# A change to a kernel

A Trainium2 kernel in raw Bass. Each change is traced through the code before it is run; then its result is given, and at the end why.

## The inputs

From the reference program:

~~~python
D_MODEL = 1024
BATCH = 1
SEQ = 2048
DEPTH = 2
GRID_W = 64
CTX_LEN = 256
N_EVEN = (DEPTH + 1) // 2
N_ODD = DEPTH // 2
EPS = 1e-6
GLA_HEADS = 4
GLA_DK = 64
GLA_DV = 128
GLA_GATE_RANK = 16
GLA_TAU = 16.0
GLA_CHUNK = 64
MLA_HEADS = 4
MLA_Q_RANK = 256
MLA_KV_RANK = 128
MLA_NOPE = 128
MLA_ROPE = 64
MLA_V = 128
ROPE_BASE = 10000.0
Q_BLOCK = 128
FOURIER_GROUPS = 4
FOURIER_GW = D_MODEL // FOURIER_GROUPS
D_FF = 2816
N_EXPERTS = 8
TOP_K = 2
D_FF_EXPERT = 3584
IN_SPLITS = (GLA_HEADS * GLA_DK, GLA_HEADS * GLA_DK, GLA_HEADS * GLA_DV, GLA_GATE_RANK, GLA_GATE_RANK,
             GLA_HEADS * GLA_DV, MLA_Q_RANK, MLA_KV_RANK, MLA_ROPE)
D_IN = (2 * GLA_HEADS * GLA_DK + 2 * GLA_HEADS * GLA_DV + 2 * GLA_GATE_RANK
        + MLA_Q_RANK + MLA_KV_RANK + MLA_ROPE)
MIX_WIDTH = GLA_HEADS * GLA_DV + MLA_HEADS * MLA_V
kernel_name = "hybrid_gla_mla_fnet_moe_dit"
~~~

The reference program's inputs, by name, type and shape:

~~~text
x: float32 [1, 2048, 1024]
c: float32 [1, 1024]
ctx: float32 [1, 256, 1024]
c_ctx: float32 [1024]
w_mod: float32 [2, 1024, 6144]
b_mod: float32 [2, 6144]
g_mix_pre: float32 [2, 1024]
g_mix_post: float32 [2, 1024]
g_ffn_pre: float32 [2, 1024]
g_ffn_post: float32 [2, 1024]
e_w_in: float32 [1, 1024, 2016]
e_w_gate_f: float32 [1, 16, 256]
e_b_gate_f: float32 [1, 256]
e_w_gate_b: float32 [1, 16, 256]
e_b_gate_b: float32 [1, 256]
e_gla_norm: float32 [1, 128]
e_q_norm: float32 [1, 256]
e_w_uq: float32 [1, 256, 768]
e_kv_norm: float32 [1, 128]
e_w_ukv: float32 [1, 128, 1024]
e_w_o: float32 [1, 1024, 1024]
e_w1: float32 [1, 1024, 2816]
e_w3: float32 [1, 1024, 2816]
e_w2: float32 [1, 2816, 1024]
o_w_o: float32 [1, 1024, 1024]
o_w_router: float32 [1, 1024, 8]
o_w1: float32 [1, 8, 1024, 3584]
o_w3: float32 [1, 8, 1024, 3584]
o_w2: float32 [1, 8, 3584, 1024]
~~~

## The kernel

This version passes the check below. Parts that the changes do not touch are left out, as marked.

~~~python
from contextlib import ExitStack
import numpy as np
import concourse.bass as bass
from concourse import mybir
F32 = mybir.dt.float32
U32 = mybir.dt.uint32
I32 = mybir.dt.int32
ALU = mybir.AluOpType
ACT = mybir.ActivationFunctionType
AXX = mybir.AxisListType.X
P = 128
BANK = 512
# ... lines 13 to 16 left out
NT = SEQ // P
NC = CTX // P
NA = NT + NC
EPS = 1e-6
HEADS = 4
DK, DV = 64, 128
RANK = 16
QR, KVR, ROPE, NOPE = 256, 128, 64, 128
D_IN = 2016
COL_Q, COL_K, COL_V, COL_Z, COL_R, COL_CQ, COL_CKV, COL_KR = 0, 256, 512, 1024, 1056, 1568, 1824, 1952
GRID_W = 64
class Memory:
    def __init__(self, nc, ctx, name):
        self.nc, self.ctx, self.name = nc, ctx, name
        self.numbers = []
        ctx.callback(self.zero)
    def zero(self):
        self.numbers.sort()
        while self.numbers:
            first = self.numbers.pop(0)
            end = first + 1
            while self.numbers and self.numbers[0] == end:
                end += 1
                self.numbers.pop(0)
            self.nc.all_engine_barrier(sems_to_clear=range(first, end))
    def sbuf(self, name, shape, dt=F32):
        return self.ctx.enter_context(self.nc.sbuf_tensor(f"{self.name}_{name}", shape, dt))
    def psum(self, name, shape, dt=F32):
        return self.ctx.enter_context(self.nc.psum_tensor(f"{self.name}_{name}", shape, dt))
    def sem(self, name):
        handle = self.ctx.enter_context(self.nc.semaphore(f"{self.name}_{name}"))
        self.numbers.append(handle.num)
        return handle
    def software_sem(self, name):
        return self.nc.alloc_semaphore(f"{self.name}_{name}")
def rows(ap, t):
    return ap.rearrange("(t p) n -> t p n", p=P)[bass.ds(t, 1)].rearrange("a p n -> p (a n)")
def enter(nc, cc, w_mod, b_mod, g_mix_pre, g_ffn_pre, g_mix_post, g_ffn_post, src, w, dst, ident_d, cols_d, gate_d):
    NB = 4
    blocks = [(b * BANK, min(D_IN, (b + 1) * BANK)) for b in range(NB)]
    WIDE = 4 * BANK
    RING = 5
# ... lines 59 to 66 left out
        W = m.sbuf("w", [P, KD, D_IN])
        X = m.sbuf("x", [P, 2, D])
# ... lines 69 to 78 left out
        ident = m.sbuf("ident", [P, P])
# ... lines 80 to 87 left out
        stat = m.sbuf("stat", [P, 2, 4])
        eps = m.sbuf("eps", [P, 1])
        psM = m.psum("psM", [P, BANK])
        psX = m.psum("psX", [P, BANK])
        psT = m.psum("psT", [P, 2, BANK])
        psO = m.psum("psO", [P, NB, BANK])
        small_in, post_in, zeroed, consts_set = (m.sem(n) for n in ("small_in", "post_in", "zeroed", "consts_set"))
        w_in = [m.sem(f"w_in{b}") for b in range(NB)]
        x_in = [m.sem(f"x_in{s}") for s in range(2)]
        c_in = [m.sem(f"c_in{s}") for s in range(RING)]
        b_in = [m.sem(f"b_in{s}") for s in range(2)]
# ... lines 99 to 101 left out
        squared, rooted, inverted, xn_done, tr_done = (m.sem(n) for n in ("squared", "rooted", "inverted", "xn_done", "tr_done"))
# ... lines 103 to 105 left out
        block = ctx.enter_context(nc.Block())
# ... lines 107 to 159 left out
        def _(pool):
            pool.memset(SIL[:, :, :], 0.0).then_inc(zeroed, 1)
            pool.memset(O[:, :, 0:COL_K], 0.0)
            pool.memset(O[:, :, COL_R:COL_CKV], 0.0).then_inc(o_cleared, 1)
            for n in range(NA):
                pool.wait_ge(banks_a, 2 * n + 2)
                pool.wait_ge(banks_v, 2 * n + 2)
                pool.dma_start(rows(dst, n), O[:, n % 2]).then_inc(o_stored[n % 2], 16)
            for s in range(2):
                pool.wait_ge(o_stored[s], 16 * (NA // 2))
# ... lines 170 to 377 left out
def dense(nc, mix_d, w_o, x0_d, gate0, cols, w1, w3, w2, gate1, x1_d, x2_d, ident_d, HX, clear):
    F = w1.shape[2]
    FW = 2 * P
    FC = F // FW
    NB = SEQ // BANK
    TB = BANK // P
    HB = BANK // 2
    HK = KD // 2
    N = FC * NB
    RING = 3
# ... lines 388 to 393 left out
    with ExitStack() as ctx:
        m = Memory(nc, ctx, "de")
        BIG = m.sbuf("big", [P, NT, D])
# ... lines 397 to 399 left out
        G = m.sbuf("g", [P, D])
        ZERO = m.sbuf("zero", [P, D])
        ident = m.sbuf("ident", [P, P])
        mod = m.sbuf("mod", [P, 2, KD])
        stat = m.sbuf("stat", [P, 2, 6, NT])
        eps = m.sbuf("eps", [P, 1])
# ... lines 406 to 416 left out
        junk = BIG[:, 15]
# ... lines 418 to 420 left out
        const_in, ident_in, g1_in, eps_set = (m.sem(n) for n in ("const_in", "ident_in", "g1_in", "eps_set"))
# ... lines 422 to 438 left out
        block = ctx.enter_context(nc.Block())
# ... lines 440 to 636 left out
        def _(act):
# ... lines 638 to 643 left out
            def norm_o(n):
# ... lines 645 to 647 left out
                nc.scalar.activation(XN[n % 2].rearrange("p (h n) -> p h n", h=2), PS[:, o_bank(n):o_bank(n) + 2], ACT.Square,
                                     accum_out=stat[:, 0, 0, n:n + 1]).then_inc(sq_o, 1)
# ... lines 650 to 720 left out
        def _(dve):
# ... lines 722 to 760 left out
            def combine(u):
# ... lines 762 to 775 left out
                nc.vector.tensor_tensor(T[:, 2], PS[:, 3, 0:HB], T[:, 1], ALU.add).then_inc(comb, 1)
# ... lines 777 to 783 left out
                nc.vector.tensor_tensor(T[:, 1], PS[:, 1 - u % 2, 0:HB], T[:, 1], ALU.add).then_inc(comb, 1)
                nc.vector.tensor_tensor(T[:, 3], PS[:, 1 - u % 2, 0:HB], T[:, 2], ALU.add).then_inc(comb, 1)
# ... lines 786 to 790 left out
                nc.vector.tensor_tensor(T[:, 1], PS[:, 2, 0:HB], T[:, 1], ALU.add).then_inc(comb, 1)
# ... lines 792 to 795 left out
                nc.vector.tensor_tensor(T[:, 2], T[:, 2], PS[:, 3, 0:HB], ALU.subtract).then_inc(comb, 1)
# ... lines 797 to 811 left out
            def add_x(t):
                dve.wait_ge(root_y, t + 1)
                nc.vector.reciprocal(stat[:, 1, 2, t:t + 1], stat[:, 1, 1, t:t + 1]).then_inc(inv_y, 1)
                dve.wait_ge(inv_y, t + 1)
                nc.vector.scalar_tensor_tensor(YA[:, t], YA[:, t], stat[:, 1, 2, t:t + 1], G[:, :], ALU.mult, ALU.mult).then_inc(scaled, 1)
# ... lines 817 to 819 left out
            def norm_x(t):
                dve.wait_ge(root_x, t + 1)
                nc.vector.reciprocal(stat[:, 1, 5, t:t + 1], stat[:, 1, 4, t:t + 1]).then_inc(inv_x, 1)
# ... lines 823 to 859 left out
        def _(pool):
# ... lines 861 to 877 left out
            for u in range(2 * N):
                weight_sums(u)
                for t in range(2 * u, min(2 * u + 2, n_clear)):
# ... lines 881 to 997 stand in the diff
    groups = [(g, min(KT, g + 4)) for g in range(0, KT, 4)]
    NCH, NG = len(chunks), len(groups)
    SCALE = float(NOPE + ROPE) ** -0.5
    NB = SEQ // BANK
# ... lines 1002 to 1014 stand in the diff
        WQ = m.sbuf("wq", [P, 2, HEADS, KVR])
        WV = m.sbuf("wv", [P, HEADS, DV])
        ident = m.sbuf("ident", [P, P])
        QPA = m.sbuf("qpa", [P, HEADS, SEQ])
        QRA = m.sbuf("qra", [P, HEADS, SEQ])
# ... lines 1020 to 1036 stand in the diff
        qp_done, qp_out = m.sem("qp_done"), m.sem("qp_out")
        s_done = m.sem("s_done")
        c_max = m.sem("c_max")
# ... lines 1040 to 1045 left out
        t_out = m.sem("t_out")
        pv_done = m.sem("pv_done")
# ... lines 1048 to 1054 stand in the diff
        block = ctx.enter_context(nc.Block())
# ... lines 1056 to 1091 stand in the diff
        def _(pool):
# ... lines 1093 to 1099 stand in the diff
                nc.gpsimd.tensor_tensor(BT[:, s, 2], B22, B12, ALU.subtract).then_inc(bt_made, 1)
                pool.wait_ge(bt_made, 4 * i + 1)
                nc.gpsimd.tensor_tensor(BT[:, s, 1], B22, BT[:, s, 0], ALU.subtract).then_inc(bt_made, 1)
                pool.wait_ge(bt_made, 4 * i + 3)
# ... lines 1104 to 1122 stand in the diff
                b, h = n // HEADS, n % HEADS
# ... lines 1124 to 1140 stand in the diff
                if u:
                    pe.wait_ge(exp_done, (u - 1) * NCH + c + 1)
                nc.tensor.matmul(ps[:, c, 0:z - a], QPA[:, h, t * P:(t + 1) * P], ckvT[:, a:z], start=True, stop=False)
            def rotary(u, c):
                t, h = u // HEADS, u % HEADS
                a, z = chunks[c]
                half = slice(c % 2 * ROPE, (c % 2 + 1) * ROPE)
                nc.tensor.matmul(ps[:, c, 0:z - a], QRA[half, h, t * P:(t + 1) * P], krT[half, a:z], start=False, stop=True).then_inc(s_done, 1)
            def turn(u, j):
# ... lines 1150 to 1155 left out
                for q in range(a, z):
                    last = nc.tensor.transpose(ps[:, 5 + k % 2, (q - a) * P:(q - a + 1) * P], PM[:, u % 2, q * P:(q + 1) * P], ident[:, :])
# ... lines 1158 to 1179 left out
            pe.wait_ge(qp_out, NB * HEADS)
            pe.wait_ge(qr_both, 32 * NROPE)
            for u in range(NU + 4):
# ... lines 1183 to 1195 left out
                for j in range(2, NG):
                    if 1 <= u <= NU:
                        turn(u - 1, j)
# ... lines 1199 to 1211 stand in the diff
                    return
                act.wait_ge(pv_done, p + 1)
# ... lines 1214 to 1224 stand in the diff
                if u < NU:
                    s = u % 2
                    act.wait_ge(neg_max, u + 1)
                    for c, (a, z) in enumerate(chunks):
                        nc.scalar.activation(PM[:, s, a:z], ps[:, c, 0:z - a], ACT.Exp, bias=top[:, s, 1:2], scale=SCALE,
# ... lines 1230 to 1245 stand in the diff
                dve.wait_ge(t_done, u * NG + j + 1)
                if j == 0 and u % 2 == 0 and p >= 2:
                    dve.wait_ge(pv_done, p - 1)
                nc.vector.tensor_copy(PT[:, p % 2, a:z, u % 2], ps[:, 5 + (u * NG + j) % 2, 0:(z - a) * P].rearrange("p (k n) -> p k n", n=P)).then_inc(t_out, 1)
            def invert(u):
# ... lines 1251 to 1254 left out
                nc.vector.reciprocal(INV[:, u:u + 1], top[:, s, 2:3]).then_inc(inv_done, 1)
# ... lines 1256 to 1273 left out
def gla(nc, proj_d, w_gate, b_gate, cum_d, rest_d, mask_d, ident_d, g, mix_d):
    C = P // 2
    QK = HEADS * DK
    W = HEADS * DV
# ... lines 1278 to 1287 left out
    with ExitStack() as ctx:
        m = Memory(nc, ctx, "gl")
        X = m.sbuf("x", [P, 2, 2 * QK])
# ... lines 1291 to 1294 left out
        LA = m.sbuf("la", [P, 2, GT, 2 * QK])
# ... lines 1296 to 1303 left out
        S = m.sbuf("s", [P, 2 * NA, HEADS, DV])
        O = m.sbuf("o", [P, NT, W])
# ... lines 1306 to 1308 left out
        ident = m.sbuf("ident", [P, P])
        one = m.sbuf("one", [P, 1])
        eps = m.sbuf("eps", [P, 1])
        G = m.sbuf("g", [P, W])
        stat = m.sbuf("stat", [P, 3, NT, HEADS])
# ... lines 1314 to 1316 left out
        psT = m.psum("psT", [P, 2, BANK])
        psS = m.psum("psS", [P, 2, BANK])
        first_in, const_in, gates_in, mask_in, gain_in = (m.sem(n) for n in ("first_in", "const_in", "gates_in", "mask_in", "gain_in"))
        wg_zeroed, zeroed, ones_set = (m.sem(n) for n in ("wg_zeroed", "zeroed", "ones_set"))
        x_in = [m.sem(f"x_in{s}") for s in range(2)]
# ... lines 1322 to 1329 left out
        outer_done, summed, squared, silu = (m.sem(n) for n in ("outer_done", "summed", "squared", "silu"))
        rooted, inverted, gained, mixed, stored = (m.sem(n) for n in ("rooted", "inverted", "gained", "mixed", "stored"))
        block = ctx.enter_context(nc.Block())
        NR = 2 * GT
        R = LA[:, :, :, :].rearrange("p a t n -> p (a t) n")
# ... lines 1335 to 1338 left out
        def _(sp):
            sp.dma_start(ident[:, :], ident_d).then_inc(first_in, 16)
            sp.dma_start(ZA[:, :, :], proj_d[:, COL_Z:COL_R].rearrange("(t p) n -> p t n", p=P)).then_inc(first_in, 16)
# ... lines 1342 to 1374 left out
        def _(pe):
# ... lines 1376 to 1472 left out
            for i, t in enumerate(backward):
                ps = psS if i % 2 else psT
# ... lines 1475 to 1502 left out
            def take(t):
                act.wait_ge(ds_done, t + 1)
                b = slot_b(2 * t)
                nc.scalar.activation(S[0:C, 2 * t:2 * t + 2].rearrange("p c h v -> p c (h v)"), psS[0:C, :], ACT.Copy)
                nc.scalar.activation(S[C:P, b:b + 2].rearrange("p c h v -> p c (h v)"), psS[C:P, :], ACT.Copy).then_inc(ds_out, 1)
# ... lines 1508 to 1642 left out
        def _(pool):
            pool.memset(WG[:, :, :, :], 0.0).then_inc(wg_zeroed, 1)
            pool.memset(AF[:, :, :], 0.0)
            pool.memset(AB[:, :, :], 0.0).then_inc(zeroed, 1)
            for t in range(NA):
                pool.wait_ge(x_in[t % 2], 16 * (t // 2 + 1))
                pool.wait_ge(exp_done, t + 1)
                for d in range(2):
                    k = X[:, t % 2, QK:2 * QK].rearrange("p (h k) -> p h k", k=DK)
                    en = EN[:, :].rearrange("p (h d k) -> p d h k", h=HEADS, d=2)[:, d]
                    last = pool.tensor_tensor(en, k, en, ALU.mult)
                last.then_inc(k_scaled, 1)
                for d in range(2):
                    k = X[:, t % 2, QK:2 * QK].rearrange("p (h k) -> p h k", k=DK)
                    er = ER[:, t % 2, 1].rearrange("p (h d k) -> p d h k", h=HEADS, d=2)[:, d]
                    last = pool.tensor_tensor(er, k, er, ALU.mult)
                last.then_inc(kh_done, 1)
# ... lines 1660 to 1665 left out
def fourier(nc, HX, tw1_d, tw2_d, dft_d, alt_d, wa_d, wb_d, x_d, order_d, gate, cols_mix, cols, w_router, iota_d, tri_d, ones_d, rows_d, level_d, x_out, xs_d,
# ... lines 1667 to 1672 left out
    TILES = [(b, t) for b, n in enumerate(BLOCKS) for t in range(n // P)]
# ... lines 1674 to 1688 left out
        G = m.sbuf("g", [P, D])
        ident = m.sbuf("ident", [P, P])
# ... lines 1691 to 1694 left out
        stat = m.sbuf("stat", [P, 6, NT])
        eps = m.sbuf("eps", [P, 1])
# ... lines 1697 to 1721 left out
        psT = m.psum("psT", [P, 2, BANK])
# ... lines 1723 to 1725 left out
        X = [HX[:, 12 + i] for i in range(4)]
        HT = [HX[:, 2 + i].rearrange("p (k n) -> p k n", k=KD) for i in range(2)]
        junk = HX[:, 4]
        WB = AT[:, :, :].rearrange("p (g h) n -> p g (h n)", h=2)
        PRE = RUN[:, len(SHIFTS) % 2, PAD:PAD + SEGS]
        w_in, const_in, tw2_in, set_up = (m.sem(n) for n in ("w_in", "const_in", "tw2_in", "set_up"))
# ... lines 1732 to 1737 left out
        x_in = [m.software_sem(f"x_in{s}") for s in range(4)]
        sq_y, root_y, inv_y, scaled, summed = (m.sem(n) for n in ("sq_y", "root_y", "inv_y", "scaled", "summed"))
        sq_x, root_x, inv_x, normed, tr_done, ht_a, ht_v = (m.sem(n) for n in ("sq_x", "root_x", "inv_x", "normed", "tr_done", "ht_a", "ht_v"))
# ... lines 1741 to 1745 left out
        block = ctx.enter_context(nc.Block())
# ... lines 1747 to 1967 left out
            def take(ch, at, n_rows, bank):
                act.wait_ge(f_done, seen[0] + 1)
                seen[0] += 1
                nc.scalar.activation(PQ[:, ch, :, at:at + n_rows], psA[:, bank % 2, 0:2 * n_rows].rearrange("p (c n) -> p c n", c=2),
                                     ACT.Copy, scale=modm[:, 1, ch:ch + 1]).then_inc(f_out, 1)
# ... lines 1973 to 2240 left out
NE = 8
# ... lines 2242 to 2265 left out
def finish(nc, ys_d, POS, GK, x_d, order_d, gate, out):
    DEPTH = 6
# ... lines 2268 to 2270 left out
        X = m.sbuf("x", [P, DEPTH, D])
        junk = m.sbuf("junk", [P, D])
        G = m.sbuf("g", [P, D])
        ORD = m.sbuf("ord", [P, NT], U32)
        stat = m.sbuf("stat", [P, 3, NT])
        eps = m.sbuf("eps", [P, 1])
        const_in, order_in, eps_set = m.sem("const_in"), m.sem("order_in"), m.sem("eps_set")
        y_in = [m.software_sem(f"y_in{s}") for s in range(DEPTH)]
        x_in = [m.sem(f"x_in{s}") for s in range(DEPTH)]
        stored = [m.software_sem(f"stored{s}") for s in range(DEPTH)]
        first, mixed, squared, rooted, inverted, scaled, summed = (
            m.sem(n) for n in ("first", "mixed", "squared", "rooted", "inverted", "scaled", "summed"))
        block = ctx.enter_context(nc.Block())
        @block.sync
        def _(sp):
            sp.dma_start(ORD[:, :], order_d).then_inc(order_in, 16)
            sp.dma_start(G[:, :], gate.rearrange("(a n) -> a n", a=1).to_broadcast([P, D])).then_inc(const_in, 16)
            for t in range(NT):
                if t >= DEPTH:
                    sp.wait_ge(stored[t % DEPTH], 16 * (t // DEPTH))
                sp.dma_start(X[:, t % DEPTH], rows(x_d, t)).then_inc(x_in[t % DEPTH], 16)
        @block.gpsimd
        def _(pool):
            def gather(t):
                if t >= DEPTH:
                    pool.wait_ge(summed, t - DEPTH + 1)
                for k in range(2):
                    pool.indirect_dma_start(out=Y[:, t % DEPTH, k], out_offset=None, in_=ys_d,
                                            in_offset=bass.IndirectOffsetOnAxis(ap=POS[:, k, t:t + 1], axis=0)).then_inc(y_in[t % DEPTH], 16)
            for t in range(DEPTH):
                gather(t)
            pool.wait_ge(order_in, 16)
            for t in range(NT):
                pool.wait_ge(summed, t + 1)
                pool.indirect_dma_start(out=out, out_offset=bass.IndirectOffsetOnAxis(ap=ORD[:, t:t + 1], axis=0),
                                        in_=X[:, t % DEPTH], in_offset=None).then_inc(stored[t % DEPTH], 16)
                if t + DEPTH < NT:
                    gather(t + DEPTH)
            for s in range(DEPTH):
                pool.wait_ge(stored[s], 16 * len(range(s, NT, DEPTH)))
        @block.scalar
        def _(act):
            act.wait_ge(eps_set, 1)
            def weigh(t):
                act.wait_ge(y_in[t % DEPTH], 32 * (t // DEPTH + 1))
                nc.scalar.activation(Y[:, t % DEPTH, 0], Y[:, t % DEPTH, 0], ACT.Copy, scale=GK[:, 0, t:t + 1]).then_inc(first, 1)
            weigh(0)
            for t in range(NT):
                if t + 1 < NT:
                    weigh(t + 1)
                act.wait_ge(mixed, t + 1)
                nc.scalar.activation(junk[:, :], Y[:, t % DEPTH, 1], ACT.Square, accum_out=stat[:, 0, t:t + 1]).then_inc(squared, 1)
                act.wait_ge(squared, t + 1)
                nc.scalar.activation(stat[:, 1, t:t + 1], stat[:, 0, t:t + 1], ACT.Sqrt, bias=eps[:, 0:1], scale=1.0 / D).then_inc(rooted, 1)
# ... lines 2325 to 2344 left out
def experts(nc, xs_d, cols, ident_d, w1, w3, w2, wt, CT, GG, GK, ys_d):
    F = w1.shape[2]
    FW = 2 * P
    FC = F // FW
    HK = KD // 2
    HM = max(HALVES)
    TILES = -(-2 * HM // P)
# ... lines 2352 to 2354 left out
    with ExitStack() as ctx:
# ... lines 2356 to 2358 left out
        X = m.sbuf("x", [P, TILES, D])
        ident = m.sbuf("ident", [P, P])
# ... lines 2361 to 2373 left out
        const_in, share, share_made = (m.sem(n) for n in ("const_in", "share", "share_made"))
        passed_sp, passed_pool, passed_act, passed_pe, passed_dve = (m.sem(n) for n in ("passed_sp", "passed_pool", "passed_act", "passed_pe", "passed_dve"))
        w1_in, w3_in, w2_in = ([m.sem(f"{n}{s}") for s in range(2)] for n in ("w1_in", "w3_in", "w2_in"))
        x_in, tr_done, half_a, half_v, t_made = (m.sem(n) for n in ("x_in", "tr_done", "half_a", "half_v", "t_made"))
# ... lines 2378 to 2386 left out
        block = ctx.enter_context(nc.Block())
# ... lines 2388 to 2418 left out
            def load_x(j):
                row = listed(sp, 0, j, ROWS_END)
                for t in range(TILES):
                    sp.dma_start(X[:, t], xs_d[bass.ds(sp.snap((row + t * P).with_bounds(min_val=0, max_val=ROWS_END + t * P)), P), :]).then_inc(x_in, 16)
# ... lines 2423 to 2681 left out
        def _(act):
            act.wait_ge(const_in, 32)
            def take(x, j, at):
                t, bank = x // 2, x if isinstance(j, int) else 7
                act.wait_ge(tr_done, x + 1 if isinstance(j, int) else j * (2 * TILES) + x + 1)
                for k in range(4, 8):
                    out = XT[:, at if isinstance(at, slice) else bass.ds(at, 1), k, t * P:(t + 1) * P].rearrange("p a n -> p (a n)")
                    last = nc.scalar.activation(out, PS[:, bank, (k - 4) * P:(k - 3) * P], ACT.Identity,
                                                bias=mod[:, 0, k:k + 1], scale=mod[:, 1, k:k + 1])
                last.then_inc(half_a, 1)
# ... lines 2692 to 2730 left out
        def _(dve):
# ... lines 2732 to 2739 left out
            def take(x, j, at):
                t, bank = x // 2, x if isinstance(j, int) else 7
                dve.wait_ge(tr_done, x + 1 if isinstance(j, int) else j * (2 * TILES) + x + 1)
                for k in range(4):
                    out = XT[:, at if isinstance(at, slice) else bass.ds(at, 1), k, t * P:(t + 1) * P].rearrange("p a n -> p (a n)")
                    last = nc.vector.tensor_scalar(out, PS[:, bank, k * P:(k + 1) * P], mod[:, 1, k:k + 1], mod[:, 0, k:k + 1], ALU.mult, ALU.add)
                last.then_inc(half_v, 1)
            def sum_parts(j, at, step):
                early = isinstance(j, int)
# ... lines 2749 to 2793 left out
            for t, h in enumerate(HALVES):
                n, ahead = sized(dve, t)
                parts = outs(h)
# ... lines 2797 to 2886 left out
def build(nc, a, out):
    def scratch(name, shape):
        return nc.dram_tensor(name, shape, F32).ap()
    cols = scratch("cols", [2, 2, P, 2, 2, KD])
    gate = scratch("gate", [2, 2, D])
    proj = scratch("proj", [NA * P, D_IN])
    mix = scratch("mix", [SEQ, D])
# ... lines 2894 to 2896 left out
    xs, ys = scratch("xs", [(NE * NT + SPARE) * P, D]), scratch("ys", [(NE * NT + SPARE) * P, D])
    wt = nc.dram_tensor("wt", [NE, a["o_w2"].shape[1] // (2 * P), P, 4, BANK], F32).ap()
    ident = a["ident"]
    enter(nc, a["cc"], a["w_mod"], a["b_mod"], a["g_mix_pre"], a["g_ffn_pre"], a["g_mix_post"], a["g_ffn_post"], a["xall"], a["e_w_in"], proj,
# ... lines 2901 to 2912 stand in the diff
        CT, GG = m.sbuf("ct", [1, 4, LIST], I32), m.sbuf("gg", [P, 3, NT])
        RI = m.sbuf("ri", [1, LIST + SEGS])
        with ExitStack() as inner:
            HX = Memory(nc, inner, "hx").sbuf("h", [P, NT, D])
            dense(nc, mix, a["e_w_o"], x[0], gate[0, 0], cols[0, 1, :, 0], a["e_w1"], a["e_w3"], a["e_w2"], gate[0, 1], x[1], x[2], ident, HX,
                  (xs, ys))
            fourier(nc, HX, a["tw1"], a["tw2"], a["dft"], a["alt"], a["w_fold_a"], a["w_fold_b"], x[2], a["order"], gate[1, 0],
                    cols[1, 0, :, 0], cols[1, 1, :, 0], a["o_w_router"], a["iota8"], a["tri"], a["ones"], a["rows"], a["level"], x[3], xs,
                    POS, CT, RI, GG, ident)
        experts(nc, xs, cols[1, 1, :, 0], ident, a["o_w1"], a["o_w3"], a["o_w2"], wt, CT, GG, GK, ys)
        finish(nc, ys, POS, GK, x[3], a["order"], gate[1, 1], x[4])
def constants():
    f = np.float32
    c = {"ident": np.eye(P, dtype=f), "iota8": np.arange(8, dtype=f)[None], "ones": np.ones((P, P), f),
         "tri": np.triu(np.ones((P, P), f), 1), }
    first = [e * SEQ for e in range(NE)] + [NE * SEQ]
    c["rows"] = np.concatenate([np.arange(LIST), np.array([first] * NS).reshape(-1)]).astype(f)[None]
# ... lines 2930 to 2941 left out
    tok = np.arange(SEQ)
# ... lines 2943 to 2946 left out
    S = np.concatenate([-sin[:, :q], sin[:, :q], -sin[:, q:], sin[:, q:]], 1).astype(f)
# ... lines 2948 to 2951 left out
    for d, upto, after in (("f", j <= i, j > i), ("b", j >= i, j < i)):
# ... lines 2953 to 3018 left out
~~~

## The check

Each version is built for the chip and then run in the instruction-level simulator with its race detector on. The run must end, and the outputs must be finite and agree with the reference within bounds. A version can fail by a data race, a semaphore race, a deadlock, NaN or inf, wrong values, a read of memory that it has not written, or a refusal by the build. The simulator fills memory that was never written with NaN and refuses most reads of bytes that still belong to an earlier tile.

## Change 1, to the kernel above

~~~diff
--- before.py
+++ after.py
@@ -881,117 +881,11 @@
                     for c in clear:
                         pool.dma_start(rows(c, t), ZERO[:, :]).then_inc(cleared, 16)
             pool.wait_ge(cleared, 16 * n_clear * len(clear))
-def mla_prepare(nc, proj_d, q_norm, kv_norm, rope_tok, ident_d, ckvT, krT, ckv, cqT):
-    W = D_IN - COL_CQ
+def mla(nc, proj_d, q_norm, kv_norm, rope_tok, w_uqT, w_uq_rope, w_ukT, w_ukv, rope_feat, ident_d, mix_d, w2_d, wt_d):
+    WX = D_IN - COL_CQ
     KV, KR = COL_CKV - COL_CQ, COL_KR - COL_CQ
-    RING = 4
-    with ExitStack() as ctx:
-        m = Memory(nc, ctx, "mp")
-        X = m.sbuf("x", [P, RING, W])
-        RT = m.sbuf("rt", [P, NA, 2, ROPE])
-        N = m.sbuf("n", [P, 2, QR])
-        R = m.sbuf("r", [P, 2, 2, ROPE])
-        RD = m.sbuf("rd", [P, 2, 2, ROPE])
-        junk = m.sbuf("junk", [P, QR])
-        junk2 = m.sbuf("junk2", [P, KVR])
-        G = m.sbuf("g", [P, KVR])
-        qn = m.sbuf("qn", [P, 2])
-        ident = m.sbuf("ident", [P, P])
-        stat = m.sbuf("stat", [P, NA, 6])
-        eps = m.sbuf("eps", [P, 1])
-        psT = m.psum("psT", [P, 2, BANK])
-        psK = m.psum("psK", [P, 2, BANK])
-        psR = m.psum("psR", [P, 2, BANK])
-        const_in, rt_in, eps_set = m.sem("const_in"), m.sem("rt_in"), m.sem("eps_set")
-        x_in = [m.sem(f"x_in{s}") for s in range(RING)]
-        squared, rooted, inverted, parts = (m.sem(n) for n in ("squared", "rooted", "inverted", "parts"))
-        ready, tr_done, out_a, out_v = (m.sem(n) for n in ("ready", "tr_done", "out_a", "out_v"))
-        block = ctx.enter_context(nc.Block())
-        @block.sync
-        def _(sp):
-            def load(n):
-                if n >= RING:
-                    sp.wait_ge(ready, n - RING + 1)
-                    sp.wait_ge(squared, 2 * (n - RING + 1))
-                sp.dma_start(X[:, n % RING], rows(proj_d[:, COL_CQ:D_IN], n)).then_inc(x_in[n % RING], 16)
-            load(0)
-            sp.dma_start(ident[:, :], ident_d).then_inc(const_in, 16)
-            sp.dma_start(G[:, :], kv_norm.to_broadcast([P, KVR])).then_inc(const_in, 16)
-            sp.dma_start(qn[:, :], q_norm).then_inc(const_in, 16)
-            load(1)
-            sp.dma_start(RT[:, :], rope_tok.rearrange("(t p) a n -> p t a n", p=P)).then_inc(rt_in, 16)
-            for n in range(2, NA):
-                load(n)
-        @block.scalar
-        def _(act):
-            act.wait_ge(const_in, 48)
-            act.wait_ge(eps_set, 1)
-            def square(n):
-                x = X[:, n % RING]
-                act.wait_ge(x_in[n % RING], 16 * (n // RING + 1))
-                nc.scalar.activation(junk[:, 0:QR], x[:, 0:QR], ACT.Square, accum_out=stat[:, n, 0:1]).then_inc(squared, 1)
-                nc.scalar.activation(junk2[:, :], x[:, KV:KV + KVR], ACT.Square, accum_out=stat[:, n, 1:2]).then_inc(squared, 1)
-                act.wait_ge(squared, n * 2 + 2)
-                nc.scalar.activation(stat[:, n, 2:3], stat[:, n, 0:1], ACT.Sqrt, bias=eps[:, 0:1], scale=1.0 / QR)
-                nc.scalar.activation(stat[:, n, 3:4], stat[:, n, 1:2], ACT.Sqrt, bias=eps[:, 0:1], scale=1.0 / KVR).then_inc(rooted, 1)
-            def take(n):
-                act.wait_ge(tr_done, n + 1)
-                for k in range(2):
-                    nc.scalar.activation(cqT[:, k, n * P:(n + 1) * P], psT[:, n % 2, k * P:(k + 1) * P], ACT.Copy, scale=qn[:, k:k + 1])
-                nc.scalar.activation(krT[:, n * P:(n + 1) * P], psR[:, n % 2, 0:P], ACT.Copy).then_inc(out_a, 1)
-            square(0)
-            square(1)
-            for n in range(NA):
-                if n + 2 < NA:
-                    square(n + 2)
-                take(n)
-        @block.vector
-        def _(dve):
-            nc.vector.memset(eps[:, :], EPS).then_inc(eps_set, 1)
-            dve.wait_ge(const_in, 48)
-            def normalise(n):
-                s = n % 2
-                x = X[:, n % RING]
-                dve.wait_ge(rooted, n + 1)
-                nc.vector.reciprocal(stat[:, n, 4:6], stat[:, n, 2:4]).then_inc(inverted, 1)
-                if n == 0:
-                    dve.wait_ge(rt_in, 16)
-                if n >= 2:
-                    dve.wait_ge(tr_done, n - 1)
-                kr = x[:, KR:KR + ROPE].rearrange("p (a u n) -> p a u n", a=2, u=2)
-                sn = RT[:, n, 1].rearrange("p (a u n) -> p a u n", a=2, u=2)
-                r1 = R[:, s, 1].rearrange("p (a u n) -> p a u n", a=2, u=2)
-                nc.vector.tensor_tensor(R[:, s, 0], x[:, KR:KR + ROPE], RT[:, n, 0], ALU.mult)
-                nc.vector.tensor_tensor(r1[:, :, 0], kr[:, :, 1], sn[:, :, 0], ALU.mult)
-                nc.vector.tensor_tensor(r1[:, :, 1], kr[:, :, 0], sn[:, :, 1], ALU.mult).then_inc(parts, 1)
-                dve.wait_ge(inverted, n + 1)
-                nc.vector.tensor_scalar(N[:, s], x[:, 0:QR], stat[:, n, 4:5], None, ALU.mult)
-                nc.vector.scalar_tensor_tensor(ckv[:, n], x[:, KV:KV + KVR], stat[:, n, 5:6], G[:, :], ALU.mult, ALU.mult)
-                dve.wait_ge(parts, n + 1)
-                nc.vector.tensor_tensor(RD[:, s], R[:, s, 0:1].to_broadcast([P, 2, ROPE]), R[:, s, 1:2].to_broadcast([P, 2, ROPE]),
-                                        ALU.add).then_inc(ready, 1)
-            def take(n):
-                dve.wait_ge(tr_done, n + 1)
-                nc.vector.tensor_copy(ckvT[:, n * P:(n + 1) * P], psK[:, n % 2, 0:P]).then_inc(out_v, 1)
-            normalise(0)
-            for n in range(NA):
-                if n + 1 < NA:
-                    normalise(n + 1)
-                take(n)
-        @block.tensor
-        def _(pe):
-            pe.wait_ge(const_in, 48)
-            for n in range(NA):
-                s = n % 2
-                pe.wait_ge(ready, n + 1)
-                if n >= 2:
-                    pe.wait_ge(out_a, n - 1)
-                    pe.wait_ge(out_v, n - 1)
-                for k in range(2):
-                    nc.tensor.transpose(psT[:, s, k * P:(k + 1) * P], N[:, s, k * P:(k + 1) * P], ident[:, :])
-                nc.tensor.transpose(psK[:, s, 0:P], ckv[:, n], ident[:, :])
-                nc.tensor.transpose(psR[:, s, 0:P], RD[:, s].rearrange("p a n -> p (a n)"), ident[:, :]).then_inc(tr_done, 1)
-def mla_attend(nc, w_uqT, w_uq_rope, w_ukT, w_ukv, rope_feat, ident_d, ckvT, krT, ckv, cqT, mix_d, w2_d, wt_d):
+    XR = 4
+    AHEAD = NC + 4
     KT = NA
     KEYS = KT * P
     chunks = [(c * BANK, min(KEYS, (c + 1) * BANK)) for c in range((KEYS + BANK - 1) // BANK)]
@@ -1002,13 +896,20 @@
     NU = NT * HEADS
     NP = NU // 2
     HALF = KT // 2
-    RING = 3
-    HB = BANK // 2
+    RING = 2
     FC = w2_d.shape[1] // (2 * P)
-    PIECES = NE * FC * 2
+    PIECES = NE * FC
     PER_T = PIECES // NT
     with ExitStack() as ctx:
         m = Memory(nc, ctx, "ma")
+        ckvT, krT, ckv = m.sbuf("ckvT", [P, NA * P]), m.sbuf("krT", [P, NA * P]), m.sbuf("ckv", [P, NA, P])
+        cqT = m.sbuf("cqT", [P, 2, NA * P])
+        R = m.sbuf("r", [P, 2, 2, ROPE])
+        RD = m.sbuf("rd", [P, 2, 2, ROPE])
+        G = m.sbuf("g", [P, KVR])
+        qn = m.sbuf("qn", [P, 2])
+        norms = m.sbuf("norms", [P, NA, 6])
+        eps = m.sbuf("eps", [P, 1])
         WUT = m.sbuf("wut", [P, HEADS, QR])
         WUR = m.sbuf("wur", [P, 2, 2, HEADS * ROPE])
         WKT = m.sbuf("wkt", [P, HEADS, KVR])
@@ -1020,17 +921,27 @@
         PM = m.sbuf("pm", [P, 2, KEYS])
         PT = m.sbuf("pt", [P, 2, KT, 2, P])
         OL = m.sbuf("ol", [P, 2, P])
-        MX = m.sbuf("mx", [P, HEADS * DV])
+        MX = m.sbuf("mx", [P, 2, HEADS * DV])
         stat = m.sbuf("stat", [P, 2, 2, 8])
         top = m.sbuf("top", [P, 2, 4])
         INV = m.sbuf("inv", [P, NU])
-        BR = m.sbuf("br", [P, RING, 2, 2, HB])
-        BT = m.sbuf("bt", [P, RING, 4, HB])
+        BT = m.sbuf("bt", [P, RING, 4, BANK])
         ps = m.psum("ps", [P, 8, BANK])
         RF = PT[:, 0].rearrange("p k h n -> p (k h n)")[:, 0:2 * SEQ].rearrange("p (a n) -> p a n", a=2)
         QC = PM[:, 0, 0:2 * BANK].rearrange("p (s n) -> p s n", s=2)
         QS = PM[:, 1, 0:2 * BANK].rearrange("p (s n) -> p s n", s=2)
+        BR = cqT[:, :, :].rearrange("p k n -> p (k n)")[:, 0:RING * 4 * BANK].rearrange("p (s h c n) -> p s h c n", s=RING, h=2, c=2)
+        early = PT[:, 1].rearrange("p k h n -> p (k h n)")
+        X = early[:, 0:XR * WX].rearrange("p (s n) -> p s n", s=XR)
+        RT = early[:, XR * WX:XR * WX + NA * 2 * ROPE].rearrange("p (t a n) -> p t a n", t=NA, a=2)
+        N = early[:, XR * WX + NA * 2 * ROPE:XR * WX + NA * 2 * ROPE + 2 * QR].rearrange("p (s n) -> p s n", s=2)
+        junk = PM[:, 0, 2 * BANK:2 * BANK + QR]
+        junk2 = PM[:, 1, 2 * BANK:2 * BANK + KVR]
         psO = ps[:, 7]
+        first_in, rt_in, eps_set = m.sem("first_in"), m.sem("rt_in"), m.sem("eps_set")
+        x_in = [m.sem(f"x_in{s}") for s in range(XR)]
+        squared, rooted, inverted, parts = (m.sem(n) for n in ("squared", "rooted", "inverted", "parts"))
+        ready, tr_done, out_a, out_v = (m.sem(n) for n in ("ready", "tr_done", "out_a", "out_v"))
         key_in, const_in = m.sem("key_in"), m.sem("const_in")
         wq_done, wq_out = m.sem("wq_done"), m.sem("wq_out")
         qr_done, qr_part, qr_out, qr_both = m.sem("qr_done"), m.sem("qr_part"), m.sem("qr_out"), m.sem("qr_both")
@@ -1048,7 +959,7 @@
         ol_out = m.sem("ol_out")
         av_done = m.sem("av_done")
         av_out = m.sem("av_out")
-        m_out = m.sem("m_out")
+        m_out = [m.sem(f"m_out{s}") for s in range(2)]
         b_in = [m.sem(f"b_in{s}") for s in range(RING)]
         bt_made = m.sem("bt_made")
         bt_stored = [m.sem(f"bt_stored{s}") for s in range(RING)]
@@ -1056,36 +967,51 @@
         NROPE = 2 * NB
         @block.sync
         def _(sp):
+            def load_x(n):
+                if n >= XR:
+                    sp.wait_ge(ready, n - XR + 1)
+                    sp.wait_ge(squared, 2 * (n - XR + 1))
+                sp.dma_start(X[:, n % XR], rows(proj_d[:, COL_CQ:D_IN], n)).then_inc(x_in[n % XR], 16)
+            load_x(0)
+            sp.dma_start(ident[:, :], ident_d).then_inc(first_in, 16)
+            sp.dma_start(G[:, :], kv_norm.to_broadcast([P, KVR])).then_inc(first_in, 16)
+            sp.dma_start(qn[:, :], q_norm).then_inc(first_in, 16)
+            load_x(1)
+            sp.dma_start(RT[:, :], rope_tok.rearrange("(t p) a n -> p t a n", p=P)).then_inc(rt_in, 16)
+            for n in range(2, XR):
+                load_x(n)
             sp.dma_start(WUT[:, :, :], w_uqT).then_inc(key_in, 16)
             sp.dma_start(WKT[:, :, :], w_ukT).then_inc(key_in, 16)
             sp.dma_start(WUR[:, :, :, :], w_uq_rope.rearrange("(k p) a n -> p k a n", p=P)).then_inc(const_in, 16)
             sp.dma_start(RF[:, :, :], rope_feat).then_inc(const_in, 16)
             sp.dma_start(WV[:, :], w_ukv.rearrange("c (h n) -> c h n", h=HEADS)[:, :, NOPE:NOPE + DV]).then_inc(const_in, 16)
-            sp.dma_start(ident[:, :], ident_d).then_inc(const_in, 16)
+            for n in range(XR, NA):
+                load_x(n)
             for r in range(NROPE):
                 b, i = r // 2, r % 2
                 tok = slice(b * BANK, (b + 1) * BANK)
                 sp.wait_ge(qr_out, r + 1)
                 sp.dma_start(QRA[ROPE:P, 2 * i, tok], QRA[0:ROPE, 2 * i, tok]).then_inc(qr_both, 16)
                 sp.dma_start(QRA[0:ROPE, 2 * i + 1, tok], QRA[ROPE:P, 2 * i + 1, tok]).then_inc(qr_both, 16)
-            w2v = w2_d.rearrange("e (f h p) (c z n) -> (e f) z p h c n", p=P, h=2, c=2, z=2)
-            wtv = wt_d.rearrange("e f p q (z n) -> (e f) z p q n", z=2)
+            w2v = w2_d.rearrange("e (f h p) n -> (e f) p h n", p=P, h=2)
+            wtv = wt_d.rearrange("e f p q n -> (e f) p q n")
             def load_piece(i):
                 if i >= RING:
                     sp.wait_ge(bt_made, 4 * (i - RING + 1))
-                for h in range(2):
-                    sp.dma_start(BR[:, i % RING, h], w2v[i // 2, i % 2, :, h]).then_inc(b_in[i % RING], 16)
+                sp.dma_start(BR[:, i % RING].rearrange("p h c n -> p h (c n)"), w2v[i]).then_inc(b_in[i % RING], 16)
+            sp.wait_ge(qp_done, NB * HEADS)
             for i in range(RING):
                 load_piece(i)
             for t in range(NT):
                 for i in range(t * PER_T, (t + 1) * PER_T):
                     sp.wait_ge(bt_made, 4 * (i + 1))
-                    sp.dma_start(wtv[i // 2, i % 2], BT[:, i % RING]).then_inc(bt_stored[i % RING], 16)
+                    sp.dma_start(wtv[i], BT[:, i % RING]).then_inc(bt_stored[i % RING], 16)
                     if i + RING < PIECES:
                         load_piece(i + RING)
                 sp.wait_ge(av_out, (t + 1) * HEADS)
-                sp.dma_start(rows(mix_d[:, HEADS * DV:2 * HEADS * DV], t), MX[:, :]).then_inc(m_out, 16)
-            sp.wait_ge(m_out, 16 * NT)
+                sp.dma_start(rows(mix_d[:, HEADS * DV:2 * HEADS * DV], t), MX[:, t % 2]).then_inc(m_out[t % 2], 16)
+            for s in range(2):
+                sp.wait_ge(m_out[s], 16 * (NT // 2))
             for s in range(RING):
                 sp.wait_ge(bt_stored[s], 16 * len(range(s, PIECES, RING)))
         @block.gpsimd
@@ -1093,7 +1019,7 @@
             for i in range(PIECES):
                 s = i % RING
                 B11, B12, B21, B22 = (BR[:, s, h, c] for h in range(2) for c in range(2))
-                pool.wait_ge(b_in[s], 32 * (i // RING + 1))
+                pool.wait_ge(b_in[s], 16 * (i // RING + 1))
                 if i >= RING:
                     pool.wait_ge(bt_stored[s], 16 * (i // RING))
                 nc.gpsimd.tensor_tensor(BT[:, s, 0], B12, B11, ALU.subtract).then_inc(bt_made, 1)
@@ -1104,19 +1030,33 @@
                 nc.gpsimd.tensor_tensor(BT[:, s, 3], BT[:, s, 1], B21, ALU.subtract).then_inc(bt_made, 1)
         @block.tensor
         def _(pe):
-            pe.wait_ge(key_in, 32)
-            for k in range(2):
-                for h in range(HEADS):
-                    last = nc.tensor.matmul(ps[:, k, h * KVR:(h + 1) * KVR], WUT[:, h, k * P:(k + 1) * P], WKT[:, h], start=True, stop=True)
-                last.then_inc(wq_done, 1)
+            pe.wait_ge(first_in, 48)
+            def turn_keys(n):
+                s = n % 2
+                pe.wait_ge(ready, n + 1)
+                if n >= 2:
+                    pe.wait_ge(out_a, n - 1)
+                    pe.wait_ge(out_v, n - 1)
+                for k in range(2):
+                    nc.tensor.transpose(ps[:, 6 + s, k * P:(k + 1) * P], N[:, s, k * P:(k + 1) * P], ident[:, :])
+                nc.tensor.transpose(ps[:, 6 + s, 2 * P:3 * P], ckv[:, n], ident[:, :])
+                nc.tensor.transpose(ps[:, 6 + s, 3 * P:4 * P], RD[:, s].rearrange("p a n -> p (a n)"), ident[:, :]).then_inc(tr_done, 1)
+            def query_weights():
+                pe.wait_ge(key_in, 32)
+                for k in range(2):
+                    for h in range(HEADS):
+                        last = nc.tensor.matmul(ps[:, k, h * KVR:(h + 1) * KVR], WUT[:, h, k * P:(k + 1) * P], WKT[:, h], start=True, stop=True)
+                    last.then_inc(wq_done, 1)
             def rope_query(r):
                 b, i = r // 2, r % 2
                 tok = slice(CTX + b * BANK, CTX + (b + 1) * BANK)
+                if r % 2 == 0:
+                    pe.wait_ge(out_a, AHEAD + 4 * b)
                 if r >= 2:
                     pe.wait_ge(qr_part, r - 1)
                 for a in range(2):
                     for k in range(2):
-                        last = nc.tensor.matmul(ps[:, 4 + 2 * (r % 2) + a], WUR[:, k, a, i * P:(i + 1) * P], cqT[:, k, tok],
+                        last = nc.tensor.matmul(ps[:, 2 + 2 * (r % 2) + a], WUR[:, k, a, i * P:(i + 1) * P], cqT[:, k, tok],
                                                 start=k == 0, stop=k == 1)
                 last.then_inc(qr_done, 1)
             def latent_query(n):
@@ -1124,17 +1064,31 @@
                 tok = slice(CTX + b * BANK, CTX + (b + 1) * BANK)
                 if n == 0:
                     pe.wait_ge(wq_out, 2)
-                if n >= 4:
-                    pe.wait_ge(qp_out, n - 3)
+                if n >= 2:
+                    pe.wait_ge(qp_out, n - 1)
                 for k in range(2):
-                    last = nc.tensor.matmul(ps[:, n % 4], WQ[:, k, h], cqT[:, k, tok], start=k == 0, stop=k == 1)
+                    last = nc.tensor.matmul(ps[:, n % 2], WQ[:, k, h], cqT[:, k, tok], start=k == 0, stop=k == 1)
                 last.then_inc(qp_done, 1)
-            pe.wait_ge(const_in, 64)
+            def next_keys(b, i):
+                if AHEAD + 4 * b + i < NA:
+                    turn_keys(AHEAD + 4 * b + i)
+            for n in range(AHEAD):
+                turn_keys(n)
+            query_weights()
+            pe.wait_ge(const_in, 48)
             for b in range(NB):
                 rope_query(2 * b)
+                next_keys(b, 0)
+                latent_query(b * HEADS)
+                next_keys(b, 1)
                 rope_query(2 * b + 1)
-                for h in range(HEADS):
-                    latent_query(b * HEADS + h)
+                latent_query(b * HEADS + 1)
+                next_keys(b, 2)
+                latent_query(b * HEADS + 2)
+                next_keys(b, 3)
+                latent_query(b * HEADS + 3)
+            pe.wait_ge(out_a, NA)
+            pe.wait_ge(out_v, NA)
             def latent(u, c):
                 t, h = u // HEADS, u % HEADS
                 a, z = chunks[c]
@@ -1199,13 +1153,46 @@
                     weigh(u, 2 * j - 1, 2 * j + 1)
         @block.scalar
         def _(act):
+            act.wait_ge(first_in, 48)
+            act.wait_ge(eps_set, 1)
+            def square(n):
+                x = X[:, n % XR]
+                act.wait_ge(x_in[n % XR], 16 * (n // XR + 1))
+                nc.scalar.activation(junk, x[:, 0:QR], ACT.Square, accum_out=norms[:, n, 0:1]).then_inc(squared, 1)
+                nc.scalar.activation(junk2, x[:, KV:KV + KVR], ACT.Square, accum_out=norms[:, n, 1:2]).then_inc(squared, 1)
+                act.wait_ge(squared, n * 2 + 2)
+                nc.scalar.activation(norms[:, n, 2:3], norms[:, n, 0:1], ACT.Sqrt, bias=eps[:, 0:1], scale=1.0 / QR)
+                nc.scalar.activation(norms[:, n, 3:4], norms[:, n, 1:2], ACT.Sqrt, bias=eps[:, 0:1], scale=1.0 / KVR).then_inc(rooted, 1)
+            def take_keys(n):
+                if n + 2 < NA:
+                    square(n + 2)
+                act.wait_ge(tr_done, n + 1)
+                for k in range(2):
+                    nc.scalar.activation(cqT[:, k, n * P:(n + 1) * P], ps[:, 6 + n % 2, k * P:(k + 1) * P], ACT.Copy, scale=qn[:, k:k + 1])
+                nc.scalar.activation(krT[:, n * P:(n + 1) * P], ps[:, 6 + n % 2, 3 * P:4 * P], ACT.Copy).then_inc(out_a, 1)
+            def next_keys(b, i):
+                if AHEAD + 4 * b + i < NA:
+                    take_keys(AHEAD + 4 * b + i)
+            def take_query(n):
+                b, h = n // HEADS, n % HEADS
+                act.wait_ge(qp_done, n + 1)
+                nc.scalar.activation(QPA[:, h, b * BANK:(b + 1) * BANK], ps[:, n % 2], ACT.Copy).then_inc(qp_out, 1)
+            square(0)
+            square(1)
+            for n in range(AHEAD):
+                take_keys(n)
             for k in range(2):
                 act.wait_ge(wq_done, k + 1)
                 nc.scalar.activation(WQ[:, k].rearrange("p h n -> p (h n)"), ps[:, k], ACT.Copy).then_inc(wq_out, 1)
-            for n in range(NB * HEADS):
-                b, h = n // HEADS, n % HEADS
-                act.wait_ge(qp_done, n + 1)
-                nc.scalar.activation(QPA[:, h, b * BANK:(b + 1) * BANK], ps[:, n % 4], ACT.Copy).then_inc(qp_out, 1)
+            for b in range(NB):
+                next_keys(b, 0)
+                take_query(b * HEADS)
+                next_keys(b, 1)
+                take_query(b * HEADS + 1)
+                next_keys(b, 2)
+                take_query(b * HEADS + 2)
+                next_keys(b, 3)
+                take_query(b * HEADS + 3)
             def finish(u):
                 p = (u - 5) // 2
                 if u % 2 == 0 or p < 0:
@@ -1214,11 +1201,11 @@
                 nc.scalar.activation(OL[:, :, :].rearrange("p h n -> p (h n)"), psO[:, 0:2 * P], ACT.Copy).then_inc(ol_out, 1)
                 act.wait_ge(inv_done, 2 * p + 2)
                 act.wait_ge(av_done, p + 1)
-                if p % 2 == 0 and p:
-                    act.wait_ge(m_out, p // 2 * 16)
+                if p % 2 == 0 and p >= 4:
+                    act.wait_ge(m_out[p // 2 % 2], p // 4 * 16)
                 for i in range(2):
                     v = 2 * p + i
-                    nc.scalar.activation(MX[:, v % HEADS * DV:(v % HEADS + 1) * DV], psO[:, (2 + i) * P:(3 + i) * P], ACT.Copy,
+                    nc.scalar.activation(MX[:, v // HEADS % 2, v % HEADS * DV:(v % HEADS + 1) * DV], psO[:, (2 + i) * P:(3 + i) * P], ACT.Copy,
                                          scale=INV[:, v:v + 1]).then_inc(av_out, 1)
             for u in range(NU + 4):
                 finish(u)
@@ -1230,16 +1217,57 @@
                                              accum_out=stat[:, s, 1, c:c + 1]).then_inc(exp_done, 1)
         @block.vector
         def _(dve):
-            dve.wait_ge(const_in, 64)
-            for r in range(NROPE):
+            nc.vector.memset(eps[:, :], EPS).then_inc(eps_set, 1)
+            dve.wait_ge(first_in, 48)
+            def normalise(n):
+                s = n % 2
+                x = X[:, n % XR]
+                dve.wait_ge(rooted, n + 1)
+                nc.vector.reciprocal(norms[:, n, 4:6], norms[:, n, 2:4]).then_inc(inverted, 1)
+                if n == 0:
+                    dve.wait_ge(rt_in, 16)
+                if n >= 2:
+                    dve.wait_ge(tr_done, n - 1)
+                kr = x[:, KR:KR + ROPE].rearrange("p (a u n) -> p a u n", a=2, u=2)
+                sn = RT[:, n, 1].rearrange("p (a u n) -> p a u n", a=2, u=2)
+                r1 = R[:, s, 1].rearrange("p (a u n) -> p a u n", a=2, u=2)
+                nc.vector.tensor_tensor(R[:, s, 0], x[:, KR:KR + ROPE], RT[:, n, 0], ALU.mult)
+                nc.vector.tensor_tensor(r1[:, :, 0], kr[:, :, 1], sn[:, :, 0], ALU.mult)
+                nc.vector.tensor_tensor(r1[:, :, 1], kr[:, :, 0], sn[:, :, 1], ALU.mult).then_inc(parts, 1)
+                dve.wait_ge(inverted, n + 1)
+                nc.vector.tensor_scalar(N[:, s], x[:, 0:QR], norms[:, n, 4:5], None, ALU.mult)
+                nc.vector.scalar_tensor_tensor(ckv[:, n], x[:, KV:KV + KVR], norms[:, n, 5:6], G[:, :], ALU.mult, ALU.mult)
+                dve.wait_ge(parts, n + 1)
+                nc.vector.tensor_tensor(RD[:, s], R[:, s, 0:1].to_broadcast([P, 2, ROPE]), R[:, s, 1:2].to_broadcast([P, 2, ROPE]),
+                                        ALU.add).then_inc(ready, 1)
+            def take_keys(n):
+                if n + 1 < NA:
+                    normalise(n + 1)
+                dve.wait_ge(tr_done, n + 1)
+                nc.vector.tensor_copy(ckvT[:, n * P:(n + 1) * P], ps[:, 6 + n % 2, 2 * P:3 * P]).then_inc(out_v, 1)
+            def next_keys(b, i):
+                if AHEAD + 4 * b + i < NA:
+                    take_keys(AHEAD + 4 * b + i)
+            def rotate(r):
                 b, i = r // 2, r % 2
                 tok = slice(b * BANK, (b + 1) * BANK)
                 dve.wait_ge(qr_done, r + 1)
-                nc.vector.tensor_tensor(QC[:, r % 2], ps[:, 4 + 2 * (r % 2)], RF[:, 0, tok], ALU.mult)
-                nc.vector.tensor_tensor(QS[:, r % 2], ps[:, 5 + 2 * (r % 2)], RF[:, 1, tok], ALU.mult).then_inc(qr_part, 1)
+                nc.vector.tensor_tensor(QC[:, r % 2], ps[:, 2 + 2 * (r % 2)], RF[:, 0, tok], ALU.mult)
+                nc.vector.tensor_tensor(QS[:, r % 2], ps[:, 3 + 2 * (r % 2)], RF[:, 1, tok], ALU.mult).then_inc(qr_part, 1)
                 dve.wait_ge(qr_part, r + 1)
                 nc.vector.tensor_tensor(QRA[0:ROPE, 2 * i, tok], QC[0:ROPE, r % 2], QS[0:ROPE, r % 2], ALU.add)
                 nc.vector.tensor_tensor(QRA[ROPE:P, 2 * i + 1, tok], QC[ROPE:P, r % 2], QS[ROPE:P, r % 2], ALU.add).then_inc(qr_out, 1)
+            normalise(0)
+            for n in range(AHEAD):
+                take_keys(n)
+            dve.wait_ge(const_in, 48)
+            for b in range(NB):
+                rotate(2 * b)
+                next_keys(b, 0)
+                next_keys(b, 1)
+                rotate(2 * b + 1)
+                next_keys(b, 2)
+                next_keys(b, 3)
             def copy(u, j):
                 p = u // 2
                 a, z = groups[j]
@@ -2901,12 +2929,8 @@
           ident, cols, gate)
     gla(nc, proj, (a["e_w_gate_f"], a["e_w_gate_b"]), (a["e_b_gate_f"], a["e_b_gate_b"]), (a["cum_f"], a["cum_b"]),
         (a["rest_f"], a["rest_b"]), a["mask"], ident, a["e_gla_norm"], mix)
-    with ExitStack() as ctx:
-        m = Memory(nc, ctx, "mla")
-        ckvT, krT, ckv = m.sbuf("ckvT", [P, NA * P]), m.sbuf("krT", [P, NA * P]), m.sbuf("ckv", [P, NA, P])
-        cqT = m.sbuf("cqT", [P, 2, NA * P])
-        mla_prepare(nc, proj, a["q_norm"], a["e_kv_norm"], a["rope_tok"], ident, ckvT, krT, ckv, cqT)
-        mla_attend(nc, a["w_uqT"], a["w_uq_rope"], a["w_ukT"], a["e_w_ukv"], a["rope_feat"], ident, ckvT, krT, ckv, cqT, mix, a["o_w2"], wt)
+    mla(nc, proj, a["q_norm"], a["e_kv_norm"], a["rope_tok"], a["w_uqT"], a["w_uq_rope"], a["w_ukT"], a["e_w_ukv"], a["rope_feat"], ident,
+        mix, a["o_w2"], wt)
     with ExitStack() as ctx:
         m = Memory(nc, ctx, "moe")
         POS, GK = m.sbuf("pos", [P, 2, NT], U32), m.sbuf("gk", [P, 2, NT])
~~~

### Trace

1. Hunks in order.
- `mla_prepare` goes, with `psT`, `psK`, `psR` and its block end; `mla` starts with `XR = 4`, `AHEAD = NC + 4 = 6`.
- `RING` 3 to 2, `PIECES = NE * FC`; `ckvT`, `krT`, `ckv`, `cqT`, `R`, `RD`, `G`, `qn`, `norms`, `eps` allocated here.
- `MX` doubled, `BT` widened; `BR` aliases `cqT`; `X`, `RT`, `N` alias `PT[:, 1]`; `junk`, `junk2` alias `PM`; new semaphores.
- `m_out` split in two.
- SP: `load_x`, `first_in`, one DMA per piece, wait on `qp_done`.
- Pool: `b_in` step 32 to 16.
- PE: `turn_keys` writes `ps[:, 6 + s]`; rope banks 2 to 5; latent banks 0, 1.
- ACT: `square`, `take_keys`, `take_query`; `MX` slot and `m_out` wait.
- DVE: `normalise`, `take_keys`, `rotate`.
- `build` calls `mla`.

2. Constants. NT = 16, NC = 2, NA = 18, KEYS = 2304, NB = 4, WX = 2016 − 1568 = 448, FC = 3584/256 = 14, PIECES = 112, PER_T = 7.

3. Do the aliases fit? `early` holds 18·2·128 = 4608 elements. `X` takes 1792, `RT` 2304 (to 4096), `N` 512 (to 4608): exact. `BR` takes 4096 of `cqT`'s 4608. `junk` spans 1024 to 1280 of 2304, beyond `QC` (0 to 1024); `junk2` spans 1024 to 1152. All inside.

4. SBUF per partition, in bytes. `ckvT`, `krT`, `ckv` 27648; `cqT` 18432; `R`, `RD` 2048; `G` 512; `norms` 432; `WUT` 4096; `WUR` 4096; `WKT` 2048; `WQ` 4096; `WV` 2048; `ident` 512; `QPA`, `QRA` 65536; `PM` 18432; `PT` 36864; `OL` 1024; `MX` 4096; `BT` 16384; `qn` 8, `eps` 4, `stat` 128, `top` 32, `INV` 256. The sum is 208732 against about 212992 (208 KiB), a margin of 4260 bytes before padding. The old total had `BR` and `BT` at 24576 and `MX` at 2048, so growth is 16384 − 24576 + 2048 + 3004 = −3140. Space is no fault.

5. Counts. `first_in` gets three DMAs, 48; `const_in` lost `ident` and has three, 48, matching PE and DVE. `b_in[s]` gets one DMA per piece, so `16 * (i // RING + 1)` holds; piece i + 2 is loaded only after `bt_made >= 4 * (i + 1)`.

6. Banks 6 and 7 in the key phase. Before, ACT read `psT` and `psR`, DVE read `psK`: different banks. Now `turn_keys(n)` puts four transposes in `ps[:, 6 + n % 2]`, columns 0 to 256 for the query latent, 256 to 384 for `ckv`, 384 to 512 for `RD`, and the last increments `tr_done`. The write side is guarded: for n ≥ 2 PE waits `out_a >= n - 1` and `out_v >= n - 1`, so both readers of key n − 2 are done.

7. Are the two readers kept apart? ACT `take_keys(n)`: `act.wait_ge(tr_done, n + 1)`, then three Copy activations from `ps[:, 6 + n % 2, ...]`. DVE `take_keys(n)`: `dve.wait_ge(tr_done, n + 1)`, then `tensor_copy(ckvT[...], ps[:, 6 + n % 2, 2 * P:3 * P])`. Both wait on the same count and read the same bank on all 128 partitions.
- n = 0: ACT runs `square(2)` and waits `tr_done >= 1`. DVE runs `normalise(1)`, which waits `rooted >= 2`, `inverted`, `parts`, then `tr_done >= 1`. `rooted >= 2` comes from `square(1)`, before ACT's read of bank 6, so it orders nothing about that read.
- In the other direction ACT's waits are `x_in[2]`, `squared`, `tr_done`. `tr_done >= 1` follows `ready >= 1`, from `normalise(0)`, before DVE's copy.
- n = 9, bank 7: DVE's `normalise(10)` waits `rooted >= 11`, from `square(10)` inside ACT's `take_keys(8)`, ahead of ACT's read for key 9. `tr_done >= 10` implies only `out_a >= 8`, `out_v >= 8`.
- n = 17: neither `square` nor `normalise` runs; both go straight to `tr_done >= 18`.
DVE never waits on `out_a` and ACT never on `out_v`. The Trainium skill, page "PSUM — Partial Sum Buffer", states that any two different engines on one bank and quadrant at once raise a collision error, a ScalarE read with a VectorE read included, and at disjoint columns too. The two reads are unordered for every key from 0 to 17: a PSUM bank conflict, first at n = 0 in bank 6.

8. Does the interleaving deadlock? `rope_query(2b)` waits `out_a >= 6 + 4b`; PE has turned keys 0 to 5 + 4b by then, and ACT takes them in order, needing between them `wq_done` and `qp_done` counts PE issued earlier. For b = 3 the wait is 18 = NA, reached. Block b reads `cqT` tiles 2 + 4b to 5 + 4b, covered. `turn_keys(6)` needs `ready >= 7`: `normalise(6)` in DVE's `take_keys(5)`, needing `square(6)` in ACT's `take_keys(4)` and `load_x(6)`, which needs `ready >= 3`. `turn_keys(7)` needs `normalise(7)`, after `rotate(0)`, whose `qr_done >= 1` was issued earlier. `turn_keys(8)` needs `normalise(8)` in `take_keys(7)`, before `rotate(1)`. No cycle appears.

9. Banks 0 to 5. `query_weights` fills banks 0, 1; `latent_query(0)` waits `wq_out >= 2`; n ≥ 2 waits `qp_out >= n - 1`. Rope banks 2 to 5 are read by DVE alone, reuse guarded by `qr_part >= r - 1`. These close.

10. `BR` over `cqT`. SP waits `qp_done >= 16`, attached to the last latent matmul; matmuls complete in program order per the same skill page, so all `cqT` reads are done. ACT's last `cqT` write precedes `out_a = 18`, which `rope_query(6)` waited for. Closed by `sp.wait_ge(qp_done, NB * HEADS)`.

11. `PT[:, 1]` and `PM` reuse. DVE's copies into `PT` wait on `t_done`, which PE raises after `pe.wait_ge(out_a, NA)` and `pe.wait_ge(out_v, NA)`; these follow all transposes of `N`, all squares and loads of `X`. Exp into `PM` follows `act.wait_ge(squared, ...)` for the junk writes and, through `qr_both`, the `QC`/`QS` reads. Banks 5, 6, 7 are covered by the same PE waits.

12. `MX`. Tile t = p // 2 uses slot t % 2. p = 4: `m_out[0] >= 16`, tile 0 stored. p = 6: `m_out[1] >= 16`. p = 30: `m_out[1] >= 112`, tiles 1 to 13. Final counts 128 each. Part of the main loop is left out and not traced.

13. Weighing. Space, counts, aliases and ordering of the rings hold, and no deadlock shows. The one open fault is the unordered ScalarE and VectorE reading of bank 6 or 7, present on every key and met at key 0. The forecast is a data race by PSUM bank conflict; a pass would need the check to leave read-against-read on one bank unreported.

Verdict before the run: it fails with a data race (chance of passing: 17 in 100).

### Result

The version failed with a data race.

~~~text
PsumBankConflict: PSUM bank conflict (core 0): Activation READ(ma_ps) and the earlier DVE READ(ma_ps) both use PSUM bank 6, partitions 0-31, and nothing orders them: the earlier instruction is DVE instruction #753 and engine Activation is only synchronized with DVE instructions through #745.
Prior Instruction I-10545 : DVE TensorCopy wait:S[ma_tr_done]>=1 out=[dt.float32@ma_ckvT_set:[[2304, 128], [1, 128]]] in=[dt.float32@ma_ps_set+3328:[[4096, 128], [1, 128]]]  update:S[ma_out_v]++1
Current Instruction I-9732 : ACT Activation wait:S[ma_tr_done]>=1 out=[dt.float32@ma_cqT_set:[[4608, 128], [1, 128]]] in=[dt.float32@ma_ps_set+3072:[[4096, 128], [1, 128]], 0, dt.float32@ma_qn_set:[[2, 128], [1, 1]], 0] func=ActivationFunctionType.Copy 
~~~

## Trying a fix

Step 7 found this fault at n = 0. DVE I-10545 reads ma_ps+3328 (bank 6, column 256), Activation I-9732 reads ma_ps+3072 (column 0), and both wait only ma_tr_done>=1. A repair can order the two reads; all eight banks are taken, so DVE should wait on out_a before copying.

~~~diff
--- before.py
+++ after.py
@@ -1245,4 +1245,5 @@
                     normalise(n + 1)
                 dve.wait_ge(tr_done, n + 1)
+                dve.wait_ge(out_a, n + 1)
                 nc.vector.tensor_copy(ckvT[:, n * P:(n + 1) * P], ps[:, 6 + n % 2, 2 * P:3 * P]).then_inc(out_v, 1)
             def next_keys(b, i):
~~~

DVE now reads key n's bank after ACT; ACT's next read of that bank, for n + 2, follows tr_done, for which PE first waited out_v >= n + 1. The new wait follows normalise(n + 1), and ACT's take_keys(n) needs earlier normalise, square, query and `ckvT` copy work, so no cycle appears. No space or count changes. The remaining risk is a second fault in the aliases or the left-out loop. Chance of passing: 87 in 100.

The patched version passed the check.

The run confirms that ordering DVE's copy after ACT's last read clears the conflict and that no deadlock or second fault appears; the patched version was not run on a chip. The patch cures the fault. It gives up the overlap of ACT's and DVE's reads of one key's bank and keeps the rest of the change. The kept `tr_done` wait is redundant, since `out_a >= n + 1` already implies it. No other printed place needs mending.

## Why change 1 failed

The deciding rule comes from the Trainium skill, page "PSUM — Partial Sum Buffer": two engines on one bank and quadrant at once collide, read against read included, even at disjoint columns. Before the change ACT read `psT` and `psR` and DVE read `psK`, each in banks of its own. A run on a chip could go wrong too: by that page, overlapping reads end the run with status 1004 and mostly return wrong data (not run on a chip).

The trace in hindsight. Step 7 decided it and holds. The result settles the doubt in step 13: the check does report a read against a read on one bank. The patched version adds one wait only, so space, counts and aliases (steps 3 to 5, 9 to 12) hold in the simulator. Step 8's interleaving ends with the new wait in place as well. Step 11 is wrong if its "same PE waits" for bank 5 are those on `out_a` and `out_v`: DVE takes key 17 in block 2 and still reads bank 5 in `rotate(7)` in block 3. What covers that read is `pe.wait_ge(qr_both, 32 * NROPE)`, which follows `qr_out`. Step 11 also rested partly on left-out lines, where `t_done` is incremented, and step 13 concerns a main loop that step 12 left partly untraced; the passing run showed no fault there.

To carry over. When a change packs outputs from separate PSUM tensors into one bank, list every engine that reads or writes that bank, and check that accesses by different engines to the same 32-partition quadrant of it are ordered, two reads included. A shared wait on the semaphore of TensorE's write does not order two reads, and disjoint columns do not help; different quadrants or different banks do.
